# A change to a kernel

A Trainium2 kernel in raw Bass for eight cores. Each change is traced through the code before it is run; then its result is given, and at the end why.

## The inputs

From the reference program:

~~~python
D_MODEL = 2048
BATCH = 8
SEQ = 2048
DEPTH = 1
HEAD_DIM = 64
N_Q_HEADS = D_MODEL // HEAD_DIM
N_KV_HEADS = 4
GQA_GROUP = N_Q_HEADS // N_KV_HEADS
WINDOW = 128
GLA_HEADS = 4
GLA_DK = (D_MODEL // 2) // GLA_HEADS
GLA_DV = D_MODEL // GLA_HEADS
GLA_GATE_RANK = 16
GLA_GATE_NORMALIZER = 16.0
GLA_CHUNK = 64
FFN_HIDDEN = ((8 * D_MODEL // 3 + 255) // 256) * 256
RMS_EPS = 1e-6
MASK_VALUE = -1e30
IN_WIDTHS = (
    N_Q_HEADS * HEAD_DIM,
    N_KV_HEADS * HEAD_DIM,
    N_KV_HEADS * HEAD_DIM,
    GLA_HEADS * GLA_DK,
    GLA_HEADS * GLA_DK,
    GLA_HEADS * GLA_DV,
    GLA_GATE_RANK,
    GLA_HEADS * GLA_DV,
    D_MODEL,
    D_MODEL,
)
D_IN = sum(IN_WIDTHS)
kernel_name = "hybrid_swa_sink_gla_swiglu_block"
def setup_inputs(seed: int = 0) -> dict:
    key = jax.random.key(seed)
    ks = jax.random.split(key, 14)
    f32 = jnp.float32
    def normal(k, shape, scale):
        return jax.random.normal(k, shape, f32) * scale
    return {
        "x": jax.random.normal(ks[0], (BATCH, SEQ, D_MODEL), f32),
        "norm1_w": 1.0 + normal(ks[1], (DEPTH, D_MODEL), 0.02),
        "w_in": normal(ks[2], (DEPTH, D_MODEL, D_IN), D_MODEL ** -0.5),
        "gla_gate_w2": normal(ks[3], (DEPTH, GLA_GATE_RANK, GLA_HEADS * GLA_DK), GLA_GATE_RANK ** -0.5),
        "gla_gate_b": normal(ks[4], (DEPTH, GLA_HEADS * GLA_DK), 0.02),
        "attn_sinks": normal(ks[5], (DEPTH, N_Q_HEADS), 0.5),
        "gla_norm_w": 1.0 + normal(ks[6], (DEPTH, GLA_DV), 0.02),
        "w_out": normal(ks[7], (DEPTH, D_MODEL, D_MODEL), D_MODEL ** -0.5),
        "norm2_w": 1.0 + normal(ks[8], (DEPTH, D_MODEL), 0.02),
        "w_ffn_gate": normal(ks[9], (DEPTH, D_MODEL, FFN_HIDDEN), D_MODEL ** -0.5),
        "w_ffn_up": normal(ks[10], (DEPTH, D_MODEL, FFN_HIDDEN), D_MODEL ** -0.5),
        "w_ffn_down": normal(ks[11], (DEPTH, FFN_HIDDEN, D_MODEL), FFN_HIDDEN ** -0.5),
        "final_norm_w": 1.0 + normal(ks[12], (D_MODEL,), 0.02),
    }
~~~

## The kernel

This version passes the check below. Parts that the changes do not touch are left out, as marked.

~~~python
import numpy as np
import concourse.bass as bass
import concourse.mybir as mybir
from collections import deque
from concourse.bass_utils import run_bass_kernel_spmd
F32 = mybir.dt.float32
BF16 = mybir.dt.bfloat16
AF = mybir.ActivationFunctionType
ALU = mybir.AluOpType
AX = mybir.AxisListType
D = 2048
T = 2048
HT = 1024
NTL = HT // 128
KC = D // 128
FF = 5632
HC = FF // 128
DIN = 12816
O_AQ, O_AK, O_AV, O_GQ, O_GK, O_GV, O_GLR, O_GR, O_GA, O_GB = (
    0, 2048, 2304, 2560, 3584, 4608, 6656, 6672, 8720, 10768)
EPS = 1e-6
NEG = -30000.0
KB = 1024
CELLS = 8
PIECES = (8, 8, 7, 7, 7, 7)
POFF = (0, 8, 16, 23, 30, 37)
LAST = len(PIECES) - 1
FIRST = ([((O_AV, 256), (O_GLR, 16)), KC * 272], [((O_AK, 256),), KC * 256], [((O_AQ, 512),), KC * 512],
         [((O_GA, 512),), KC * 512])
class Signal:
    def __init__(self, nc, name, values, step=1):
        self.sem = nc.alloc_semaphore(name=name)
        self.name = name
        self.step = step
        self.n = 0
        self.values = values.setdefault(name, {})
        self.final = values["final"]
    def up(self, key):
        self.n += self.step
        assert not self.final or self.values[key] == self.n, (self.name, key)
        self.values[key] = self.n
        return self.sem, self.step
    def at(self, key):
        return self.values[key] if self.final else self.values.get(key, self.step)
class Queue:
    def __init__(self, engine):
        self.e = engine
        self.seen = {}
    def wait_ge(self, sig, key):
        v = sig.at(key)
        if self.seen.get(sig.name, 0) < v:
            self.e.wait_ge(sig.sem, v)
            self.seen[sig.name] = v
def sb(nc, name, off, shape, dt):
    n = 1
    for s in shape:
        n *= s
    flat = nc.alloc_sbuf_tensor_at(name, [128, n], dt, offset=off)[:, :]
    if len(shape) == 1:
        return flat
    if len(shape) == 2:
        return flat.rearrange("p (a b) -> p a b", a=shape[0])
    return flat.rearrange("p (a b c) -> p a b c", a=shape[0], b=shape[1])
NBIG, NUP, NDN = 30, HC, 4 * len(PIECES)
NHALF = NBIG + NUP + NDN
NLOADS = 2 * NHALF
def cells_of(i):
    half, n = divmod(i, NHALF)
    ring = 4 - 4 * half
    if n < NBIG:
        c = 2 * ((n + 2 * half) % 4)
        return c, c + 1
    if n < NBIG + NUP:
        return ring + (n - NBIG) % 4,
    return (ring + n - NBIG - NUP) % CELLS,
def turned_by_dma(h, t):
    return h < 3 or t < 4
def banks_of(u):
    return (0, 1, 2, 3) if u % 2 == 0 else (4, 5, 6, 7)
def make_plan():
    plan = []
    put = plan.append
# ... lines 83 to 85 left out
    def bank(pool, *freed):
        lst = pools[pool]
        b = lst[turn[pool] % len(lst)]
        turn[pool] += 1
        return b, hold(b, *freed)
    def hold(b, *freed):
        before, held[b] = held[b], freed
        return before
# ... lines 94 to 96 left out
    def load():
        i = count["load"]
        if i == NLOADS or any(cell_busy[c] for c in cells_of(i)):
            return False
        put(("load", i, sum([cell_freed[c] for c in cells_of(i)], ())))
        for c in cells_of(i):
            cell_busy[c] = True
        count["load"] = i + 1
        return True
    def take():
        i = count["take"]
        count["take"] = i + 1
        return i
    def done_with(i, key):
        free_cells(cells_of(i), key)
    def free_cells(cells, key):
        for c in cells:
            cell_busy[c], cell_freed[c] = False, (key,)
        while load():
            pass
    chain_q, side_q, par = deque(), deque(), []
    def step(q):
        while q:
            try:
                next(q[0])
                return
            except StopIteration:
                q.popleft()
    def step_all():
        for gen in list(par):
            try:
                next(gen)
            except StopIteration:
                par.remove(gen)
    def tick():
        step(chain_q)
        step(side_q)
        step_all()
    def drain_par():
        while par:
            step_all()
    def drain(q):
        while q:
            for _ in q.popleft():
                pass
    def spaced(gen):
        for _ in gen:
            yield
            yield
    def sleep(n):
        for _ in range(n):
            yield
    def turned(norm, half, t, qs):
        for q in qs:
            b, prev = bank("s", ("d_nm", ("x", norm, half, t, q)))
            put(("turn", norm, half, t, q, b, prev))
    def norm1_tile(t):
        put(("n1_sq", 0, t))
        yield
        put(("n1_sc", 0, t))
        yield
        turned(1, 0, t, range(2))
        yield
    def norm1_next():
        yield from sleep(24)
        for t in range(0, NTL, 2):
            for u in (t, t + 1):
                put(("n1_sq", 1, u))
                yield
            if t > 0:
                put(("x_mul", t - 2))
                put(("x_mul", t - 1))
            yield
            for u in (t, t + 1):
                put(("n1_sc", 1, u))
                yield
            for u in (t, t + 1):
                for q in range(4):
                    put(("x_turn", u, q))
                    yield
            yield from sleep(5)
            for u in (t + 2, t + 3):
                if u < NTL:
                    put(("x_load", 1, u))
                yield
            yield from sleep(4)
        put(("x_mul", NTL - 2))
        put(("x_mul", NTL - 1))
        yield
    def norm2_tile(half, t):
        put(("n2_sc", half, t))
        yield
        turned(2, half, t, (0, 1))
        yield
    def glr_tile(half, t):
        yield
        yield
        b, prev = bank("s", ("a_pj", ("glr", half, t)))
        put(("glr", half, t, b, prev))
        yield
    def w2_split():
        for i in range(5):
            put(("w2", i))
            yield
            if i == 0:
                yield
# ... lines 203 to 237 left out
    def gates_side(half, h):
        yield from gates_pre(half, h, 0)
        put(("gt_exp", half, h, 0))
        yield
        yield from gates_pre(half, h, 1)
    def chain_pair(half, h, t0):
        def c1(t):
            ba, pa = bank("s", ("d_ch", ("am", half, h, t)))
            bk, pk = (None, None) if turned_by_dma(h, t) else bank("s", ("a_ch", ("kt", half, h, t)))
            put(("c1", half, h, t, ba, pa, bk, pk))
        def c2(t):
            bo, po = bank("s", ("d_ch", ("G", half, h, t)))
            b0, p0 = bank("s", ("d_ch", ("S", half, h, t, 0)))
            b1, p1 = bank("s", ("d_ch", ("S", half, h, t, 1)))
            put(("c2", half, h, t, bo, po, (b0, b1), (p0, p1)))
            if turned_by_dma(h, t):
                put(("G_turn", half, h, t))
        def c3(t):
            b, p = (None, None) if turned_by_dma(h, t) else bank("s", ("d_ch", ("mT", half, h, t)))
            put(("c3", half, h, t, b, p))
# ... lines 258 to 296 left out
        def settle():
            drain(chain_q)
            gate_bank[0] = "s"
            if h == 0 and half == 0:
                put(("v_prev",))
            if h + 1 < 4:
                side_q.append(gates_side(half, h + 1))
            put(("s_init", half, h))
            put(("k_turn", half, h))
# ... lines 306 to 337 left out
    def out_projection(half):
        for n in range(4 * NTL):
# ... lines 340 to 342 left out
            if g == 0 and t == 6:
                drain(chain_q)
            b, prev = bank("m", ("d_wo", ("h", half, n)))
            put(("wo", half, n, i, b, prev))
            if t == NTL - 1:
                done_with(i, ("p_wo", (half, n)))
            if 2 <= n < 4 * NTL - 4:
                put(("wo_x", half, n + 4))
            put(("wo_add", half, n, b))
            if g == 3:
                put(("n2_sum", half, t))
            tick()
            if g == 3:
                par.append(norm2_tile(half, t))
        put(("wo_st", half, 4 * NTL - 1))
        if half == 0:
            put(("s_save", 3))
    def ffn_up(half):
        sums = range(4 * half, 4 * half + 4)
        for c in sums:
            cell_busy[c] = True
        ig, iu = take(), take()
        def classic(sub, tb):
            n = 2 * tb + sub
            bg, pg = bank("m", ("a_ff", ("s", half, n)))
            put(("fg", half, n, sub, tb, ig, bg, pg))
            tick()
            bu, pu = bank("m", ("d_ff", (half, sub, tb)))
            put(("fu", half, n, sub, tb, iu, bu, pu))
            if (sub, tb) == (1, 1):
                done_with(ig, ("p_ff", ("g", half, n)))
                done_with(iu, ("p_ff", ("u", half, n)))
            tick()
# ... lines 376 to 400 left out
        up = u % 2
# ... lines 402 to 407 left out
        def product(m, b, first):
            put(("prod", half, u, m, i, b, done[b] if first else (), first))
            if m % 2:
                tick()
        def w_sum(name):
            if u + 1 < NUP:
                put(("w_sum", half, u + 1, name))
# ... lines 415 to 435 left out
    def final_first(t):
        put(("f_sum", 0, t))
        for g in range(4):
            put(("f_ld", t, g))
            yield
        yield from sleep(2)
        for g in range(4):
            put(("f_sc", t, g))
            yield
            put(("f_st", t, g))
        yield from sleep(3)
    def scale_last():
        for g in range(3):
            put(("t_pre", g))
            yield
    def tail_last(t):
        put(("f_sum", 1, t))
        put(("t_last", t))
        yield
    def tail_tile(t):
        put(("f_sum", 1, t))
        yield
        put(("t_tile", t))
        if t in (0, 1):
            yield
            put(("t_ld", t + 2))
# ... lines 462 to 508 left out
    norm1 = [norm1_tile(t) for t in range(NTL)]
    def norm_step(t, n=1):
        if t < NTL:
            for _ in range(n):
                next(norm1[t])
# ... lines 514 to 518 left out
    for half in range(2):
        if half == 1:
            put(("w2_load",))
        put(("gnw", half))
        iv, ik = take(), take()
        if half == 0:
            norm_step(0)
            norm_step(1)
            for _ in range(3):
                load()
            norm_step(0, 2)
            norm_step(1)
        for t in range(NTL):
            if half == 0:
                norm_step(t + 2)
                norm_step(t + 1)
                norm_step(t + 2)
            b, prev = bank("m", ("a_pj", ("v", half, t)))
            put(("v", half, t, iv, b, prev))
            par.append(glr_tile(half, t))
            tick()
        for tb in range(2):
            for kp in range(2):
                b, prev = bank("m", ("d_k", (1, half, tb, kp)), ("a_pj", ("k", 0, half, tb, kp)))
                put(("k", half, tb, kp, ik, b, prev))
                tick()
# ... lines 545 to 551 left out
        for kvh in range(4):
# ... lines 553 to 579 left out
def build_program(nc, values):
    def din(name, shape):
        return nc.dram_tensor(name, list(shape), F32, kind="ExternalInput").ap()
# ... lines 583 to 598 left out
    out = nc.dram_tensor("out", [T, D], F32, kind="ExternalOutput").ap()
    hd = nc.dram_tensor("hd", [T, D], F32, kind="Internal").ap()
    w2d = nc.dram_tensor("w2d", [96, 1024], BF16, kind="Internal").ap()
    sd = nc.dram_tensor("sd", [4, 128, 1024], F32, kind="Internal").ap()
# ... lines 603 to 609 left out
    def at(off, shape, dt):
        n = 4 if dt == F32 else 2
        for s in shape:
            n *= s
        assert off + n <= 212736, (off, shape)
        names[0] += 1
        return off, n, names[0], shape, dt
    def alloc(name, off, shape, dt):
        off, _, i, shape, dt = at(off, shape, dt)
        return sb(nc, "%s%d" % (name, i), base + off, shape, dt)
    identb = alloc("identb", 0, [128], BF16)
    nw = alloc("nw", 256, [2, KC], F32)
# ... lines 622 to 626 left out
    ssb = alloc("ssb", 1280, [64], F32)
# ... lines 628 to 635 left out
    XO = C0 + 64 * KB
    X = alloc("X", XO, [KC, HT], BF16)
    MT = XO + 32 * KB
# ... lines 639 to 643 left out
    kT = [alloc("kT", M0 + o_ * KB, [HT], BF16) for o_ in (44, 46, 36, 38)]
# ... lines 645 to 690 left out
    xs = [dict([(n, alloc("xs", C0 + (32 * h + 8 + 8 * j) * KB, [8, 512], BF16)) for j, n in enumerate("ABC")],
               D=xq[0, 1], E=xq[1, 0]) for h in range(2)]
# ... lines 693 to 696 left out
    fnw_sb = alloc("fnw_sb", W0 + 8 * KB, [D], F32)
    xn0 = [alloc("xn", M0 + o_ * KB, [D], BF16) for o_ in (0, 4, 12, 16, 20, 24, 28, 32)]
    cst_tmp = alloc("cst_tmp", W0, [4, 128], F32)
    tail = [alloc("tail", C0 + 2 * KB * q, [512], F32) for q in range(8)]
    ps = [nc.alloc_psum_tensor("ps%d" % i, [128, 512], F32) for i in range(3)]
    psS = nc.alloc_psum_tensor("psS", [128, 4, 512], F32)
    ps += [psS[:, i, :] for i in range(4)]
    ps.append(nc.alloc_psum_tensor("ps7", [128, 512], F32))
    sview = psS[:, :, :].rearrange("p b (c k) -> p (b c) k", c=2)
    def turned8(b):
        return ps[b][:, :].bitcast(BF16).rearrange("p (a b) -> p a b", a=8)
    def turned_view(b):
        return ps[b][:, 0:256].bitcast(BF16).rearrange("p (a b) -> p a b", a=4)
    def flat(ap):
        return ap.rearrange("p a b -> p (a b)")
    def col(j):
        return stat[:, j:j + 1]
    def norm_cols(norm, t):
        j = {1: 0, 2: 24, "f": 48, "g": 72}[norm] + 3 * t
        return col(j), col(j + 1), col(j + 2)
    def xbuf(half, t):
        return xn0[t] if half == 0 else xnr[t % 2]
    def hview(half, t, g):
        r0 = half * HT + t * 128
        return hd[r0:r0 + 128, g * 512:(g + 1) * 512]
    def oview(half, t, g):
        r0 = half * HT + t * 128
        return out[r0:r0 + 128, g * 512:(g + 1) * 512]
# ... lines 725 to 730 left out
        for kvh in range(1, 4):
# ... lines 732 to 747 left out
    def weights(i):
        c = cells_of(i)
        return wsl[c[0] // 2] if len(c) == 2 else wcl[c[0]]
    def slot_cols(i, n):
        return weights(i)[:, 0:KC * n].rearrange("p (k c) -> p k c", k=KC)
    def w_quarter(i, r, c):
        return slot_cols(i, 256)[:, 8 * r:8 * r + 8, 128 * c:128 * c + 128]
    def w_extra(half, u, name):
        return wx[half][(3 * u + "ADE".index(name)) % 4]
    def ff_load(half, u):
        return half * NHALF + NBIG + u
    def sig(name, step=1):
        return Signal(nc, name, values, step)
    def dsig(name):
        return Signal(nc, name, values, 16)
    p_tr, p_pj, p_at, p_ch, p_wo, p_ff, p_dn = [sig(s) for s in (
        "p_tr", "p_pj", "p_at", "p_ch", "p_wo", "p_ff", "p_dn")]
    a_nm, a_pj, a_at, a_gt, a_gl, a_ch, a_wo, a_ff, a_dn, a_fin = [sig(s) for s in (
        "a_nm", "a_pj", "a_at", "a_gt", "a_gl", "a_ch", "a_wo", "a_ff", "a_dn", "a_fin")]
    d_c, d_nm, d_k, d_at, d_w2, d_gt, d_gl, d_ch, d_wo, d_ff, d_dn, d_fin, d_xs, d_ws = [sig(s) for s in (
        "d_c", "d_nm", "d_k", "d_at", "d_w2", "d_gt", "d_gl", "d_ch", "d_wo", "d_ff", "d_dn", "d_fin", "d_xs", "d_ws")]
    g_rs_, g_sp, g_sg, g_at, g_mi, g_gb, g_ch, g_ff, g_fin = [sig(s) for s in (
        "g_rs", "g_sp", "g_sg", "g_at", "g_mi", "g_gb", "g_ch", "g_ff", "g_fin")]
# ... lines 771 to 791 left out
    def tensor_program(pe):
        on = Queue(pe)
        def bank_free(prev):
            for s, key in prev:
                on.wait_ge(signals[s], key)
        def loaded(i):
            on.wait_ge(l_w[cells_of(i)[0]], (i, len(loads[i]) - 1))
        def group(o, lhs, rhs, n=KC):
            for k in range(n):
                ins = pe.matmul(o, lhsT=lhs(k), rhs=rhs(k), start=k == 0, stop=k == n - 1)
            return ins
        def turned4(tv, src, n=4):
            for j in range(n):
                ins = pe.transpose(out=tv[:, j, :], in_=src(j), identity=identb)
            return ins
        def feat(i, c0, tb, b, n=512):
            w = slot_cols(i, n)
            return group(ps[b][:, :], lambda k: w[:, k, c0:c0 + 128], lambda k: X[:, k, tb * 512:(tb + 1) * 512])
        def tok(i, n, t, b):
            w = slot_cols(i, n)
            return group(ps[b][:, 0:n], lambda k: X[:, k, t * 128:(t + 1) * 128], lambda k: w[:, k, 0:n])
        def x_block(norm, half, tb):
            for t in range(tb * 4, tb * 4 + 4):
                on.wait_ge(d_nm, ("x", norm, half, t, 1))
        for kind, *st in plan:
            if kind == "turn":
                norm, half, t, q, b, prev = st
                src = xbuf(half, t) if norm == 1 else hb[t]
                on.wait_ge(d_c, "cst")
                on.wait_ge(d_nm, ("sc", norm, half, t))
                bank_free(prev)
                turned4(turned8(b), lambda j: src[:, (q * 8 + j) * 128:(q * 8 + j + 1) * 128], 8).then_inc(
                    *p_tr.up((norm, half, t, q)))
            elif kind == "v":
                half, t, i, b, prev = st
                loaded(i)
                on.wait_ge(d_nm, ("x", 1, half, NTL - 1 if half else t, 1))
                bank_free(prev)
                tok(i, 272, t, b).then_inc(*p_pj.up(("v", half, t)))
            elif kind == "glr":
                half, t, b, prev = st
                on.wait_ge(g_sp, (half, t, 4))
                bank_free(prev)
                pe.transpose(out=turned_view(b)[0:96, 0, :], in_=gst[t % 4], identity=identb).then_inc(
                    *p_tr.up(("glr", half, t)))
            elif kind == "k":
# ... lines 838 to 847 left out
            elif kind == "at_score":
# ... lines 849 to 855 left out
                    on.wait_ge(g_mi, "k_prev")
                bank_free(prev)
                for pr in range(4):
                    for hf in range(2):
                        hs = slice(hf * 64, hf * 64 + 64)
                        o = ps[3 + hf * 2 + pr // 2]
                        c0 = (pr % 2) * 256
                        q = a_q[tb][hs, pr, n * 128:(n + 1) * 128]
                        if gb > 0:
                            ins = pe.matmul(o[:, c0:c0 + 256], lhsT=q, rhs=kT[kvh][hs, (gb - 1) * 128:(gb + 1) * 128],
                                            start=True, stop=True)
                        else:
                            if half == 1:
                                pe.matmul(o[:, c0:c0 + 128], lhsT=q, rhs=kprev[hs, kvh, :], start=True, stop=True)
                            ins = pe.matmul(o[:, c0 + 128:c0 + 256], lhsT=q, rhs=kT[kvh][hs, 0:128], start=True,
                                            stop=True)
                ins.then_inc(*p_at.up(("score", half, i)))
            elif kind == "at_pv":
                half, i, prev = st
                kvh, tb, n = i // 8, i // 4 % 2, i % 4
# ... lines 876 to 885 left out
                for j, (v, p) in enumerate(blocks):
                    for hf in range(2):
                        ins = pe.matmul(ps[7][hf * 64:hf * 64 + 64, :], lhsT=v, rhs=p[:, hf * 4:hf * 4 + 4, :],
                                        start=j == 0, stop=j == len(blocks) - 1)
                ins.then_inc(*p_at.up(("pv", half, i)))
            elif kind == "gt_mm":
                half, h, tb, dk, b, prev = st
# ... lines 893 to 898 left out
                pe.matmul(ps[b][:, :], lhsT=w2S[0:96, h * 256 + dk * 128:h * 256 + (dk + 1) * 128],
                          rhs=glrS[0:96, tb * 512:(tb + 1) * 512], start=True, stop=True).then_inc(
                    *p_ch.up(("gt", half, h, tb, dk)))
            elif kind in ("gq", "gk"):
# ... lines 903 to 911 left out
            elif kind == "c1":
# ... lines 913 to 916 left out
                for dk in range(2):
                    ins = pe.matmul(ps[ba][:, 0:128], lhsT=ki[:, dk, cs], rhs=qd[:, dk, cs], start=dk == 0,
                                    stop=dk == 1)
                ins.then_inc(*p_ch.up(("att", half, h, t)))
                if not turned_by_dma(h, t):
                    bank_free(pk)
# ... lines 923 to 1005 left out
    def scalar_program(act):
        on = Queue(act)
        on.wait_ge(d_c, "pconst")
        act.activation(out=ssb[:, 0:1], in_=pconst[:, 0:1], func=AF.Square).then_inc(*a_nm.up("table"))
        for kind, *st in plan:
# ... lines 1011 to 1201 left out
            elif kind == "dn_ev":
# ... lines 1203 to 1208 left out
                act.activation(out=junk[t % 3], in_=dst, func=AF.Square,
                               accum_out=ssb[:, 32 + t * 4 + g:32 + t * 4 + g + 1]).then_inc(*a_dn.up((half, n)))
            elif kind == "t_last":
                t, = st
                r = norm_cols("f", t)[2]
                on.wait_ge(g_rs_, ("f", 1, t))
                for g in (0, 1):
                    if g == 0:
# ... lines 1217 to 1219 left out
    def vector_program(dve):
        on = Queue(dve)
        tt, stt, ts = dve.tensor_tensor, dve.scalar_tensor_tensor, dve.tensor_scalar
        def out_rows(half, hc):
            if half == 1 and hc >= 36:
                for j in range(4):
                    on.wait_ge(s_f[j], NTL - 1)
        for kind, *st in plan:
            if kind == "init":
                dve.memset(pconst, -0.5).then_inc(*d_c.up("pconst"))
                on.wait_ge(l_c[1], 0)
                for j, dst in enumerate((identb, tri, trip, triq)):
                    ins = dve.tensor_copy(out=dst, in_=cst_tmp[:, j, :])
                ins.then_inc(*d_c.up("cst"))
            elif kind == "n1_sc":
                half, t = st
                on.wait_ge(g_rs_, (1, half, t))
                b = xbuf(half, t)
                ts(out=b, in0=b, scalar1=norm_cols(1, t)[2], scalar2=None, op0=ALU.mult).then_inc(
                    *d_nm.up(("sc", 1, half, t)))
            elif kind == "n2_sc":
                half, t = st
                on.wait_ge(a_wo, ("h", half, 3 * NTL + t))
                on.wait_ge(g_rs_, (2, half, t))
                ts(out=hb[t], in0=hb[t], scalar1=norm_cols(2, t)[2], scalar2=None, op0=ALU.mult).then_inc(
                    *d_nm.up(("sc", 2, half, t)))
            elif kind == "turn":
                norm, half, t, q, b, prev = st
                on.wait_ge(p_tr, (norm, half, t, q))
                on.wait_ge(l_c[0 if norm == 1 else 2], 0)
                w = nw[:, norm - 1, q * 8:(q + 1) * 8].unsqueeze(2).to_broadcast([128, 8, 128])
                tt(out=X[:, q * 8:(q + 1) * 8, t * 128:(t + 1) * 128], in0=turned8(b), in1=w,
                   op=ALU.mult).then_inc(*d_nm.up(("x", norm, half, t, q)))
            elif kind == "k":
                half, tb, kp, i, b, prev = st
                on.wait_ge(p_pj, ("k", half, tb, kp))
                for a in (0, 1):
                    if a == 1:
                        on.wait_ge(a_pj, ("k", 1, half, tb, kp))
                    dve.tensor_copy(out=kT[kp * 2 + a][0:64, tb * 512:(tb + 1) * 512],
                                    in_=ps[b][a * 64:a * 64 + 64, :]).then_inc(*d_k.up((a, half, tb, kp)))
# ... lines 1261 to 1264 left out
            elif kind == "w2":
# ... lines 1266 to 1269 left out
                if i == 1:
                    on.wait_ge(l_w2r, 0)
                    dve.tensor_copy(out=p[0], in_=w[0]).then_inc(*d_w2.up("p0"))
                    on.wait_ge(d_w2, "p0")
                    tt(out=w[1], in0=w[0], in1=p[0], op=ALU.subtract).then_inc(*d_w2.up("r1"))
                elif i == 2:
                    on.wait_ge(d_w2, "r1")
                    dve.tensor_copy(out=p[1], in_=w[1]).then_inc(*d_w2.up("p1"))
                    on.wait_ge(d_w2, "p1")
                    tt(out=w[0], in0=w[1], in1=p[1], op=ALU.subtract).then_inc(*d_w2.up("r2"))
                elif i == 3:
                    on.wait_ge(d_w2, "r2")
                    dve.tensor_copy(out=p[2], in_=w[0]).then_inc(*d_w2.up("p2"))
                    on.wait_ge(l_c[5], 0)
                    ts(out=o, in0=p[0], scalar1=w2m[0:96, 0:1], scalar2=None, op0=ALU.mult).then_inc(*d_w2.up("o0"))
                elif i == 4:
                    on.wait_ge(d_w2, "o0")
                    stt(out=o, in0=p[1], scalar=w2m[0:96, 1:2], in1=o, op0=ALU.mult, op1=ALU.add).then_inc(
                        *d_w2.up("o1"))
                    on.wait_ge(d_w2, "o1")
                    stt(out=o, in0=p[2], scalar=w2m[0:96, 2:3], in1=o, op0=ALU.mult, op1=ALU.add).then_inc(
                        *d_w2.up("w2"))
            elif kind == "at_score":
# ... lines 1293 to 1296 left out
                mq = triq.bitcast(mybir.dt.uint16).unsqueeze(1).to_broadcast([128, 8, 128])
                dve.copy_predicated(a_sel, mq, sview[:, :, 128:256]).then_inc(*d_at.up(("sel", half, i)))
                on.wait_ge(d_at, ("sel", half, i))
                dve.tensor_reduce(out=sm[:, 0, :], in_=a_sel, axis=AX.X, op=ALU.max).then_inc(
                    *d_at.up(("max", half, i)))
                on.wait_ge(d_k, ("sink", half))
# ... lines 1303 to 1380 left out
            elif kind == "gr":
                half, h, t, i, b, prev = st
                rs = g_rs[t % 4]
                on.wait_ge(a_gl, ("r", half, h, t))
                stt(out=rs, in0=g_tmp[t % 2], scalar=1.0, in1=ps[b][:, :], op0=ALU.add, op1=ALU.mult).then_inc(
                    *d_gl.up(("r", half, h, t)))
            elif kind == "gb":
# ... lines 1388 to 1390 left out
                on.wait_ge(d_gl, ("r", half, h, t))
                stt(out=rs, in0=g_tmp[t % 2], scalar=1.0, in1=rs, op0=ALU.add, op1=ALU.mult).then_inc(
                    *d_gl.up(("b", half, h, t)))
            elif kind == "c1":
# ... lines 1395 to 1398 left out
            elif kind == "c2":
                half, h, t, bo, po, bu, pu = st
                on.wait_ge(a_gt, ("c", half, h, t // 4))
                for dk in range(2):
                    S = Sst[h % 2][:, dk, :]
# ... lines 1404 to 1407 left out
                    stt(out=S, in0=ps[bu[dk]][:, :], scalar=g_sc[h % 2][:, 1, dk, t:t + 1], in1=g_S2[dk], op0=ALU.mult,
                        op1=ALU.add).then_inc(*d_ch.up(("S", half, h, t, dk)))
                on.wait_ge(g_rs_, ("g", half, h, t))
                on.wait_ge(g_gb, (half, h, t))
                stt(out=g_G[t % 2], in0=ps[bo][:, :], scalar=norm_cols("g", t % 4)[2], in1=g_rs[t % 4], op0=ALU.mult,
                    op1=ALU.mult).then_inc(*d_ch.up(("G", half, h, t)))
            elif kind == "c3":
                half, h, t, b, prev = st
                mv = mT[:, h * 4:(h + 1) * 4, t * 128:(t + 1) * 128]
                if not turned_by_dma(h, t):
                    on.wait_ge(p_ch, ("G", half, h, t))
                    G = turned_view(b)
                else:
                    on.wait_ge(x_G[t % 2], (half, h, t))
                    G = g_GT[t % 2]
                tt(out=mv, in0=G, in1=mv, op=ALU.add).then_inc(*d_ch.up(("mT", half, h, t)))
            elif kind == "x_mul":
                t, = st
                xv = X[:, :, t * 128:(t + 1) * 128]
                on.wait_ge(x_n[t % 2], (t, 3))
                tt(out=xv, in0=xv, in1=nw[:, 0, :].unsqueeze(2).to_broadcast([128, KC, 128]), op=ALU.mult).then_inc(
                    *d_nm.up(("x", 1, 1, t, 1)))
            elif kind == "wo_add":
                half, n, b = st
                on.wait_ge(p_wo, (half, n))
                on.wait_ge(l_h[n % 8], ("x", half, n))
                tt(out=hw[n % 8], in0=ps[b][:, :], in1=hw[n % 8], op=ALU.add).then_inc(*d_wo.up(("h", half, n)))
            elif kind == "fu":
                half, n, sub, tb, i, b, prev = st
                on.wait_ge(p_ff, ("u", half, n))
                on.wait_ge(a_ff, ("s", half, n))
                if half == 0:
                    on.wait_ge(s_S[0], 2)
                    on.wait_ge(s_S[1], 3)
                tt(out=ffT[:, sub, tb * 512:(tb + 1) * 512], in0=ps[b][:, :], in1=silu[n % 3], op=ALU.mult).then_inc(
                    *d_ff.up((half, sub, tb)))
            elif kind == "x_sum":
                half, name = st
                for t in range(4 if name == "C" else NTL):
                    on.wait_ge(d_nm, ("x", 2, half, t, 1))
                on.wait_ge(p_wo, (half, 4 * NTL - 1))
                if name == "E":
                    on.wait_ge(p_ff, ("u", half, 1))
                    on.wait_ge(d_xs, (half, "C"))
                elif name == "D":
                    on.wait_ge(p_ff, ("u", half, 3))
                    on.wait_ge(d_xs, (half, "B"))
                q0, q1 = {"A": ((0, 0), (1, 1)), "B": ((0, 1), (1, 1)), "C": ((0, 0), (1, 0)), "D": ((0, 1), (0, 0)),
                          "E": ((1, 0), (1, 1))}[name]
                tt(out=xs[half][name], in0=xq[q0], in1=xq[q1], op=ALU.subtract if name in "DE" else ALU.add).then_inc(
                    *d_xs.up((half, name)))
            elif kind == "w_sum":
# ... lines 1460 to 1471 left out
                tt(out=dst, in0=w_quarter(i, *q0), in1=w_quarter(i, *q1),
                   op=ALU.subtract if name in "BC" else ALU.add).then_inc(*d_ws.up((half, u, name)))
            elif kind == "u_z":
                half, u, b = st
# ... lines 1476 to 1492 left out
            elif kind == "u_f":
# ... lines 1494 to 1496 left out
                on.wait_ge(d_ff, ("d", half, u))
                tt(out=y, in0=y, in1=ps[b][:, :], op=ALU.add).then_inc(*d_ff.up(("f", half, u)))
            elif kind == "u_e":
                half, u, b = st
# ... lines 1501 to 1554 left out
            elif kind == "t_last":
                t, = st
                r = norm_cols("f", t)[2]
                on.wait_ge(g_rs_, ("f", 1, t))
                on.wait_ge(g_fin, 2)
                y = yX[:, 3, 1536:2048]
# ... lines 1561 to 1564 left out
    def gpsimd_program(pool):
        on = Queue(pool)
        tt, ts, copy = pool.tensor_tensor, pool.tensor_scalar, pool.tensor_copy
        def rstd(cols, n, f, key):
            ss, mean, r = cols
            ts(out=mean, in0=ss, scalar1=f / n, scalar2=f * EPS, op0=ALU.mult, op1=ALU.add).then_inc(
                *g_rs_.up(("mean",) + key))
            on.wait_ge(d_c, "pconst")
            on.wait_ge(g_rs_, ("mean",) + key)
            tt(out=r, in0=mean, in1=pconst[:, 0:1], op=ALU.pow).then_inc(*g_rs_.up(key))
        for kind, *st in plan:
            if kind == "x_load":
# ... lines 1577 to 1586 left out
            elif kind == "load":
# ... lines 1588 to 1590 left out
                for p, (how, c0, c1, src) in enumerate(loads[i]):
                    if how == "cols":
                        dst = slot_cols(i, 512)[:, :, c0:c1]
                    else:
                        dst = weights(i)[:, c0:c1]
                        if len(src.shape) == 3:
                            dst = dst.rearrange("p (k c) -> p k c", k=src.shape[1])
                    pool.dma_start(out=dst, in_=src).then_inc(*l_w[cells_of(i)[0]].up((i, p)))
            elif kind == "n1_sq":
                half, t = st
                on.wait_ge(a_nm, (half, t))
                rstd(norm_cols(1, t), D, 1.0, (1, half, t))
            elif kind == "n2_sum":
                half, t = st
                pair, s0 = ssb[:, t * 4:t * 4 + 2], norm_cols(2, t)[0]
                on.wait_ge(a_wo, ("sq", half, 3 * NTL + t))
                tt(out=pair, in0=pair, in1=ssb[:, t * 4 + 2:t * 4 + 4], op=ALU.add).then_inc(
                    *g_rs_.up(("pair", half, t)))
                on.wait_ge(g_rs_, ("pair", half, t))
                tt(out=s0, in0=ssb[:, t * 4:t * 4 + 1], in1=ssb[:, t * 4 + 1:t * 4 + 2], op=ALU.add).then_inc(
                    *g_rs_.up(("sum", half, t)))
                on.wait_ge(g_rs_, ("sum", half, t))
                rstd(norm_cols(2, t), D, 1.0, (2, half, t))
            elif kind == "f_sum":
                half, t = st
                on.wait_ge(d_fin, ("sum", half, t))
                rstd(norm_cols("f", t), D, 1.0, ("f", half, t))
            elif kind == "v":
                half, t, i, b, prev = st
                s_ = gst[t % 4]
                z, r1 = gr[t % 4][:, 0, 0:16], gr[t % 4][:, 1, 0:16]
                on.wait_ge(a_pj, ("z", half, t))
                if t >= 4:
                    on.wait_ge(p_tr, ("glr", half, t - 4))
                copy(out=s_[:, 0:48].rearrange("p (a b) -> p a b", a=3),
                     in_=z.unsqueeze(1).to_broadcast([128, 3, 16])).then_inc(*g_sp.up((half, t, 0)))
                on.wait_ge(g_sp, (half, t, 0))
                tt(out=r1, in0=z, in1=s_[:, 0:16], op=ALU.subtract).then_inc(*g_sp.up((half, t, 1)))
                on.wait_ge(g_sp, (half, t, 1))
                copy(out=s_[:, 48:80].rearrange("p (a b) -> p a b", a=2),
                     in_=r1.unsqueeze(1).to_broadcast([128, 2, 16])).then_inc(*g_sp.up((half, t, 2)))
                on.wait_ge(g_sp, (half, t, 2))
                tt(out=z, in0=r1, in1=s_[:, 48:64], op=ALU.subtract).then_inc(*g_sp.up((half, t, 3)))
# ... lines 1634 to 1643 left out
            elif kind == "k_prev":
                on.wait_ge(d_k, (1, 0, 1, 1))
                on.wait_ge(a_pj, ("k", 0, 0, 1, 1))
                for kk in range(4):
                    ins = copy(out=kprev[:, kk, :], in_=kT[kk][:, HT - 128:HT])
                ins.then_inc(*g_mi.up("k_prev"))
            elif kind == "v_prev":
                on.wait_ge(a_pj, ("v", 0, NTL - 1))
                copy(out=vprev, in_=vT[:, NTL - 1, :].rearrange("p (a b) -> p a b", a=4)).then_inc(*g_mi.up("v_prev"))
            elif kind == "g":
# ... lines 1654 to 1657 left out
                ts(out=a_sg[tb][:, pr, :], in0=a_tmp[pr % 2], scalar1=0.5, scalar2=0.5, op0=ALU.mult,
                   op1=ALU.add).then_inc(*g_sg.up((half, kvh, tb, pr)))
            elif kind == "at_sum":
                half, i = st
                P = a_P[i % 3]
                on.wait_ge(d_at, ("sum", half, i))
                tt(out=P, in0=P, in1=a_sd[i % 4][:, 4, :].unsqueeze(2).to_broadcast([128, 8, 128]),
                   op=ALU.mult).then_inc(*g_at.up((half, i)))
# ... lines 1666 to 1718 left out
    def sync_program(sp):
        on = Queue(sp)
        for kind, *st in plan:
# ... lines 1722 to 1787 left out
            elif kind == "wo_x":
# ... lines 1789 to 1791 left out
                if n >= 8:
                    on.wait_ge(s_h[n % 8], ("x", half, n - 8))
                    on.wait_ge(a_wo, ("h", half, n - 8))
                else:
                    on.wait_ge(a_gt, ("c", half, 3, 1))
# ... lines 1797 to 1819 left out
                half, g, t, b = st
                n = g * NTL + t
                if not (half == 1 and (t >= 4 or g == 3)):
                    on.wait_ge(d_dn, (half, g, t))
                    sp.dma_start(out=hview(half, t, g), in_=hsl[n % 4]).then_inc(*s_h[n % 4].up(("d", half, n)))
            elif kind == "fnw":
                j, = st
                if j == 0:
                    for t in range(NTL):
                        on.wait_ge(p_tr, (2, 1, t, 1))
                else:
                    on.wait_ge(d_ff, (1, NUP - 2, 0))
                sp.dma_start(out=(fnw_a, fnw_sb)[j], in_=fnw).then_inc(*l_fn.up(j))
            elif kind == "f_ld":
                t, g = st
                on.wait_ge(s_h[(g * NTL + t) % 4], ("d", 0, g * NTL + t))
                if t > 0:
                    on.wait_ge(s_f[g], t - 1)
                sp.dma_start(out=fsl[g], in_=hview(0, t, g)).then_inc(*l_f[g].up(t))
# ... lines 1839 to 1884 left out
def build_nc():
    values = {"final": False}
    build_program(bass.Bass("TRN2", target_bir_lowering=False), values)
    values["final"] = True
    nc = bass.Bass("TRN2", target_bir_lowering=False)
    build_program(nc, values)
    return nc
def _consts():
    j = np.arange(128)[:, None]
    i = np.arange(128)[None, :]
    cst = np.zeros((128, 4, 128), np.float32)
    cst[:, 0, :] = np.eye(128, dtype=np.float32)
    cst[:, 1, :] = np.where(j <= i, 1.0, 0.0)
    cst[:, 2, :] = np.where(j > i, 1.0, 0.0)
    cst[:, 3, :] = np.where(i <= j, 1.0, 0.0)
    return cst
def _w2m():
    m = np.zeros((128, 4), np.float32)
    for blk, piece in enumerate((0, 1, 2, 0, 1, 0)):
        m[blk * 16:(blk + 1) * 16, piece] = 1.0
    return m
def _col_layout(v):
    return np.ascontiguousarray(np.asarray(v, np.float32).reshape(KC, 128).T)
def _run(w, cols):
    b = np.concatenate([w[:, c:c + n] for c, n in cols], axis=1).reshape(KC, 128, -1)
    return np.ascontiguousarray(b.transpose(1, 0, 2).reshape(128, -1))
def make_in_maps(inputs, ncores=8):
# ... lines 1912 to 1917 left out
    shared = {
# ... lines 1919 to 1929 left out
        "w2r": np.ascontiguousarray(np.tile(f(inputs["gla_gate_w2"])[0], (6, 1))),
# ... lines 1931 to 1940 left out
def kernel(**inputs):
    nc = build_nc()
    in_maps = make_in_maps(inputs, 8)
    res = run_bass_kernel_spmd(nc, in_maps, core_ids=list(range(8)))
    return np.stack([np.asarray(r["out"], dtype=np.float32) for r in res.results], axis=0)
~~~

## The check

Each version is built for the chip and then run in the instruction-level simulator with its race detector on. The run must end, and the outputs must be finite and agree with the reference within bounds. A version can fail by a data race, a semaphore race, a deadlock, NaN or inf, wrong values, a read of memory that it has not written, or a refusal by the build. The simulator fills memory that was never written with NaN and refuses most reads of bytes that still belong to an earlier tile. The race detector takes semaphore waits and drains, with what follows from them, as order. Queue order serves between TensorE's matmuls and transposes, except in the row-tile case below; on another engine it does not order a compute instruction's write after an earlier compute instruction's read, whatever the distance. It also counts as data races, when nothing orders them, two engines on one PSUM bank and 32-partition quadrant, reads included; two matmuls from different row tiles of one tiling mode into one bank and quadrant; and two Pool instructions in which different Q7 cores both read or both write the same 16 partitions, the cores being counted from each operand's start partition. A wait on an engine's compute instruction covers its earlier compute instructions. Most reads of SBUF or PSUM bytes last written under another tensor's name are refused, padding included.

## Change 1, to the kernel above

~~~diff
--- before.py
+++ after.py
@@ -155,7 +155,7 @@
         yield
         put(("n1_sc", 0, t))
         yield
-        turned(1, 0, t, range(2))
+        turned(1, 0, t, range(4))
         yield
     def norm1_next():
         yield from sleep(24)
@@ -184,9 +184,13 @@
         put(("x_mul", NTL - 1))
         yield
     def norm2_tile(half, t):
+        put(("n2_sum", half, t))
+        yield
         put(("n2_sc", half, t))
         yield
         turned(2, half, t, (0, 1))
+        yield
+        turned(2, half, t, (2, 3))
         yield
     def glr_tile(half, t):
         yield
@@ -349,8 +353,6 @@
             if 2 <= n < 4 * NTL - 4:
                 put(("wo_x", half, n + 4))
             put(("wo_add", half, n, b))
-            if g == 3:
-                put(("n2_sum", half, t))
             tick()
             if g == 3:
                 par.append(norm2_tile(half, t))
@@ -527,12 +529,10 @@
             for _ in range(3):
                 load()
             norm_step(0, 2)
-            norm_step(1)
         for t in range(NTL):
             if half == 0:
                 norm_step(t + 2)
-                norm_step(t + 1)
-                norm_step(t + 2)
+                norm_step(t + 1, 2)
             b, prev = bank("m", ("a_pj", ("v", half, t)))
             put(("v", half, t, iv, b, prev))
             par.append(glr_tile(half, t))
@@ -703,8 +703,6 @@
     ps += [psS[:, i, :] for i in range(4)]
     ps.append(nc.alloc_psum_tensor("ps7", [128, 512], F32))
     sview = psS[:, :, :].rearrange("p b (c k) -> p (b c) k", c=2)
-    def turned8(b):
-        return ps[b][:, :].bitcast(BF16).rearrange("p (a b) -> p a b", a=8)
     def turned_view(b):
         return ps[b][:, 0:256].bitcast(BF16).rearrange("p (a b) -> p a b", a=4)
     def flat(ap):
@@ -812,7 +810,7 @@
             return group(ps[b][:, 0:n], lambda k: X[:, k, t * 128:(t + 1) * 128], lambda k: w[:, k, 0:n])
         def x_block(norm, half, tb):
             for t in range(tb * 4, tb * 4 + 4):
-                on.wait_ge(d_nm, ("x", norm, half, t, 1))
+                on.wait_ge(d_nm, ("x", norm, half, t, 3))
         for kind, *st in plan:
             if kind == "turn":
                 norm, half, t, q, b, prev = st
@@ -820,12 +818,12 @@
                 on.wait_ge(d_c, "cst")
                 on.wait_ge(d_nm, ("sc", norm, half, t))
                 bank_free(prev)
-                turned4(turned8(b), lambda j: src[:, (q * 8 + j) * 128:(q * 8 + j + 1) * 128], 8).then_inc(
+                turned4(turned_view(b), lambda j: src[:, (q * 4 + j) * 128:(q * 4 + j + 1) * 128]).then_inc(
                     *p_tr.up((norm, half, t, q)))
             elif kind == "v":
                 half, t, i, b, prev = st
                 loaded(i)
-                on.wait_ge(d_nm, ("x", 1, half, NTL - 1 if half else t, 1))
+                on.wait_ge(d_nm, ("x", 1, half, NTL - 1 if half else t, 3))
                 bank_free(prev)
                 tok(i, 272, t, b).then_inc(*p_pj.up(("v", half, t)))
             elif kind == "glr":
@@ -862,8 +860,10 @@
                         c0 = (pr % 2) * 256
                         q = a_q[tb][hs, pr, n * 128:(n + 1) * 128]
                         if gb > 0:
-                            ins = pe.matmul(o[:, c0:c0 + 256], lhsT=q, rhs=kT[kvh][hs, (gb - 1) * 128:(gb + 1) * 128],
-                                            start=True, stop=True)
+                            for r in (0, 64):
+                                k0 = (gb - 1) * 128 + r
+                                ins = pe.matmul(o[r:r + 64, c0 + r:c0 + r + 192], lhsT=q[:, r:r + 64],
+                                                rhs=kT[kvh][hs, k0:k0 + 192], start=True, stop=True)
                         else:
                             if half == 1:
                                 pe.matmul(o[:, c0:c0 + 128], lhsT=q, rhs=kprev[hs, kvh, :], start=True, stop=True)
@@ -1227,6 +1227,7 @@
         for kind, *st in plan:
             if kind == "init":
                 dve.memset(pconst, -0.5).then_inc(*d_c.up("pconst"))
+                dve.memset(psS[:, :, :], 0.0)
                 on.wait_ge(l_c[1], 0)
                 for j, dst in enumerate((identb, tri, trip, triq)):
                     ins = dve.tensor_copy(out=dst, in_=cst_tmp[:, j, :])
@@ -1237,9 +1238,13 @@
                 b = xbuf(half, t)
                 ts(out=b, in0=b, scalar1=norm_cols(1, t)[2], scalar2=None, op0=ALU.mult).then_inc(
                     *d_nm.up(("sc", 1, half, t)))
+            elif kind == "n2_sum":
+                half, t = st
+                on.wait_ge(a_wo, ("h", half, 3 * NTL + t))
+                dve.tensor_reduce(out=norm_cols(2, t)[0], in_=ssb[:, t * 4:t * 4 + 4], axis=AX.X, op=ALU.add).then_inc(
+                    *d_nm.up(("sum", 2, half, t)))
             elif kind == "n2_sc":
                 half, t = st
-                on.wait_ge(a_wo, ("h", half, 3 * NTL + t))
                 on.wait_ge(g_rs_, (2, half, t))
                 ts(out=hb[t], in0=hb[t], scalar1=norm_cols(2, t)[2], scalar2=None, op0=ALU.mult).then_inc(
                     *d_nm.up(("sc", 2, half, t)))
@@ -1247,8 +1252,8 @@
                 norm, half, t, q, b, prev = st
                 on.wait_ge(p_tr, (norm, half, t, q))
                 on.wait_ge(l_c[0 if norm == 1 else 2], 0)
-                w = nw[:, norm - 1, q * 8:(q + 1) * 8].unsqueeze(2).to_broadcast([128, 8, 128])
-                tt(out=X[:, q * 8:(q + 1) * 8, t * 128:(t + 1) * 128], in0=turned8(b), in1=w,
+                w = nw[:, norm - 1, q * 4:(q + 1) * 4].unsqueeze(2).to_broadcast([128, 4, 128])
+                tt(out=X[:, q * 4:(q + 1) * 4, t * 128:(t + 1) * 128], in0=turned_view(b), in1=w,
                    op=ALU.mult).then_inc(*d_nm.up(("x", norm, half, t, q)))
             elif kind == "k":
                 half, tb, kp, i, b, prev = st
@@ -1426,7 +1431,7 @@
                 xv = X[:, :, t * 128:(t + 1) * 128]
                 on.wait_ge(x_n[t % 2], (t, 3))
                 tt(out=xv, in0=xv, in1=nw[:, 0, :].unsqueeze(2).to_broadcast([128, KC, 128]), op=ALU.mult).then_inc(
-                    *d_nm.up(("x", 1, 1, t, 1)))
+                    *d_nm.up(("x", 1, 1, t, 3)))
             elif kind == "wo_add":
                 half, n, b = st
                 on.wait_ge(p_wo, (half, n))
@@ -1444,7 +1449,7 @@
             elif kind == "x_sum":
                 half, name = st
                 for t in range(4 if name == "C" else NTL):
-                    on.wait_ge(d_nm, ("x", 2, half, t, 1))
+                    on.wait_ge(d_nm, ("x", 2, half, t, 3))
                 on.wait_ge(p_wo, (half, 4 * NTL - 1))
                 if name == "E":
                     on.wait_ge(p_ff, ("u", half, 1))
@@ -1602,14 +1607,7 @@
                 rstd(norm_cols(1, t), D, 1.0, (1, half, t))
             elif kind == "n2_sum":
                 half, t = st
-                pair, s0 = ssb[:, t * 4:t * 4 + 2], norm_cols(2, t)[0]
-                on.wait_ge(a_wo, ("sq", half, 3 * NTL + t))
-                tt(out=pair, in0=pair, in1=ssb[:, t * 4 + 2:t * 4 + 4], op=ALU.add).then_inc(
-                    *g_rs_.up(("pair", half, t)))
-                on.wait_ge(g_rs_, ("pair", half, t))
-                tt(out=s0, in0=ssb[:, t * 4:t * 4 + 1], in1=ssb[:, t * 4 + 1:t * 4 + 2], op=ALU.add).then_inc(
-                    *g_rs_.up(("sum", half, t)))
-                on.wait_ge(g_rs_, ("sum", half, t))
+                on.wait_ge(d_nm, ("sum", 2, half, t))
                 rstd(norm_cols(2, t), D, 1.0, (2, half, t))
             elif kind == "f_sum":
                 half, t = st
@@ -1826,7 +1824,7 @@
                 j, = st
                 if j == 0:
                     for t in range(NTL):
-                        on.wait_ge(p_tr, (2, 1, t, 1))
+                        on.wait_ge(p_tr, (2, 1, t, 3))
                 else:
                     on.wait_ge(d_ff, (1, NUP - 2, 0))
                 sp.dma_start(out=(fnw_a, fnw_sb)[j], in_=fnw).then_inc(*l_fn.up(j))
~~~

### Trace

1. Hunks in order.
- `norm1_tile`: `turned` covers q 0..3 instead of 0..1.
- `norm2_tile`: adds an `n2_sum` step and a second pair of turns. `out_projection` loses its own `n2_sum`.
- Main loop: the norm-1 stepping is rearranged.
- `turned8` is removed. Turns use `turned_view`, four blocks per bank in 256 fp32 columns.
- `x_block`, `v`, `x_mul`, `x_sum`: key `("x", ..., 1)` becomes `3`. `fnw` waits on p_tr q 3.
- `at_score`, gb > 0: one M=128, N=256 matmul becomes two with M=64, N=192.
- `init`: adds a memset of `psS`, which is banks 3..6.
- DVE gains `n2_sum` (a reduce of four ssb columns). `n2_sc` loses its a_wo wait. Pool's `n2_sum` keeps only `rstd`.

2. Norm-1 stepping. The generator stops after sq, after sc and after the turns. The prologue gives sq0, sq1, sc0, turns of 0. Trip t=0 gives sq2, sc1, turns of 1, then `v` 0. Trip t=3 gives sq5, sc4, turns of 4, `v` 3. Trip t=6 skips sq8 and gives sc7, turns of 7. Trip t=7 does nothing. Each generator gets exactly three `next` calls, so no StopIteration escapes, and every tile's turns precede its `v` in the plan. This closes.

3. Turn indices. PE reads `src[:, (q*4+j)*128 : ...]`, so q=3, j=3 ends at column 2048. DVE writes `X[:, q*4:(q+1)*4, ...]`, and q=3 ends at 16 = KC. The weight is `nw[..., 12:16]` broadcast to [128, 4, 128], matching `turned_view`. Four bf16 blocks are 512 elements, or 1 KiB of a 2 KiB bank. Pairs are aligned with unit step, the form in which the Trainium skill says a 2-byte transpose lands each element at its own address. Each q takes its own bank from pool "s", freed by `("d_nm", ("x", norm, half, t, q))`. That key is raised once by the DVE `turn`, and the next holder waits for it through `prev`. DVE raises q=0..3 in order, so waiting for q=3 covers the others.

4. Renamed keys. In half 1, norm 1, only `x_mul` raises the x key, now `("x", 1, 1, t, 3)`. The `v` line asks for `(1, 1, 7, 3)` and `x_block` for `3`; both exist. A surviving use of `1` for norm 1, half 1 would be a missing key at the second build; the printed lines hold none. For `fnw`, q=3 is the last transpose of hb[t], so every read precedes the load.

5. Score operands. Here `q` is [64, 128] on partitions hf*64..+64, and `q[:, r:r+64]` is [64, 64]. The moving slice starts at `(gb-1)*128 + r`. At gb=1, r=0 it is 0..192; at gb=4, r=64 it is 448..640; at gb=7, r=64 it is 832..1024, exactly HT. Outputs are rows r..r+64, columns c0+r..c0+r+192. With c0=256, r=64 the end is 512, one bank. Row starts 0 and 64 are legal column-tile positions, and K=64 at start 0 or 64 is a legal row tile.

6. Do two row tiles share a bank? The bank is `3 + hf*2 + pr//2`: hf=0 uses 3 and 4, hf=1 uses 5 and 6. The row tile follows hf alone, so within a score they never meet. The r=0 and r=64 matmuls differ by column tile and write quadrants 0,1 and 2,3. Each has start and stop, so a cleared bit loses no pending sum. `then_inc` stays on the last matmul, and the Trainium skill says matmuls complete in program order.

7. Which scores are now missing? Rows 0..63 lack own-block columns 64..127 (offsets 192..255); rows 64..127 lack previous-block columns 0..63. The mask `triq` is 1 where column <= row. `copy_predicated` takes the own block, `sview[:, :, 128:256]`, only there. For row 63 the largest own column used is 63, which is written. For row 64, columns 0..64 come from the own block, so the unwritten previous columns 0..63 are replaced. For row 127, all 128 come from the own block. The first fill of `a_sel` is left out, but this mask fits a previous-block fill. The maximum is taken over `a_sel` after the selection, so stale scores do not enter it.

8. Are the unwritten bytes still read, and were they ever written? A whole-block read touches them. `dve.memset(psS[:, :, :], 0.0)` writes all four banks, and `ps[3..6]` and `sview` are views of the same `psS`, so the name matches. It is an fp32 write, legal from VectorE into PSUM. Later stale contents are PE results under that name.

9. Is the memset ordered with the first PE write of banks 3..6? It carries no increment, but the later identb copies raise `d_c` "cst" on the same engine, and a wait there covers earlier instructions. The first printed PE work is the turn, with `on.wait_ge(d_c, "cst")` before its transposes. ACT begins with SBUF only. No bank conflict follows.

10. The new reduce: who wrote `ssb[:, t*4:t*4+4]`? ACT's Square accumulations did. Pool formerly waited for `("sq", half, 24 + t)`; DVE now waits for `("h", half, 24 + t)`. If ACT raises "h" before the Square, the reduce races with its fourth column. ACT's `wo_add` is left out. Printed evidence: the old `n2_sc` waited for "h" in addition to g_rs, which already followed "sq". That wait was needed only if "h" came later. `wo_x` also releases hw[n % 8] on "h". Both suit "sq" first, "h" last, though this is not proof.

11. Removed wait in `n2_sc`. DVE's own `n2_sum` of the same tile waited for "h" earlier in the plan, so hb[t] is complete. g_rs supplies the scale. Pool waits for `("sum", 2, half, t)` before reading column 0. The half-1 reduce overwrites that column after DVE passed the half-0 g_rs wait. ACT's half-1 squares wait for `d_wo` from a DVE instruction later than the half-0 reduce. Shapes are [128, 4] to [128, 1] along X, legal on DVE.

12. Could the longer `norm2_tile` deadlock the FFN? It now needs four steps. Tile 3 is appended after the tick of n=27; ticks 28..31 give sum, sc and both turn pairs, so tb 0 is ready. Tile 7 is appended after tick 31 and needs four more. `classic` ticks twice. The printed `x_sum` waits fit n = 2*tb + sub taken 0, 1, 2, 3, so two tb=0 calls give four ticks before tb=1 reads tiles 4..7. That is just enough even without `drain_par`. The call order and the placing of `x_sum` A and B are left out; one placed within those ticks would make DVE wait for its own later turn.

13. Weighing. No certain fault appears. Two possibilities remain behind omitted lines: the order of "h" and "sq" (a race), and an `x_sum` placed before the last turns (a deadlock). The printed waits speak against the first, and the tick count fits against the second. The riskiest new access is the read of unwritten score columns, closed by the `psS` memset ahead of "cst" and by `triq`. The forecast is that it passes.

Verdict before the run: it passes the check (chance of passing: 79 in 100).

### Result

The version passed the check. It also gave the right result on a Trainium2 chip.

## Why change 1 passed

A near version read memory that it had not written, or went out of bounds:

~~~text
RuntimeError: Attempt to read data for psum tensor psS (id: 4) accessed memory that's partially uninitialized
~~~

From that version to this one:

~~~diff
--- before.py
+++ after.py
@@ -1228,4 +1228,5 @@
             if kind == "init":
                 dve.memset(pconst, -0.5).then_inc(*d_c.up("pconst"))
+                dve.memset(psS[:, :, :], 0.0)
                 on.wait_ge(l_c[1], 0)
                 for j, dst in enumerate((identb, tri, trip, triq)):
~~~

The riskiest point is `at_score` for gb > 0. The old matmul wrote 256 columns of all 128 rows. The new pair leaves two corners of each 256-column slot unwritten: rows 0..63 at offsets 192..255 and rows 64..127 at offsets 0..63.

The near version differs only by lacking `dve.memset(psS[:, :, :], 0.0)`, and the simulator stopped there on a `psS` read that was "partially uninitialized". The message names no reader. In half 0 the first score has gb = 0 and writes the own-block columns of all rows, so the missing bytes are likely in the previous-block columns, read by a line that is left out. The removal of `turned8` may share in this: its turns filled all 512 fp32 columns of a bank, those of `turned_view` fill 256, and the bank lists of the pools are not printed.

The memset writes all four banks under the name `psS`. It precedes the `identb` copies that raise `d_c` "cst", and the PE turn waits for "cst".

Initialised is not the same as correct: `triq` is 1 where column <= row. Own columns 64..127 are therefore never selected in rows 0..63, and in rows 64..127 own columns 0..63 replace the missing previous ones. The deciding rule, no read of unwritten memory, is stated in the check and shown by the message.

The trace in hindsight. The forecast was right. Steps 7 to 9 decided it: the missing corners, the mask and the memset ahead of "cst". Step 3 counted the half bank that a turn now fills but did not ask whether the old whole-bank turns had initialised `psS`. Step 7 rested on the left-out fill of `a_sel`, step 8 on an unprinted previous-block read. Step 10 guessed the order of "h" and "sq"; step 11 took an ACT wait on `d_wo` that is not printed; step 12 lacked the order of the FFN calls. The pass shows no race and no deadlock there, so both doubts named in step 13 are settled for the simulator. The correct chip result adds one good run, not a proof of order.

To carry over. When a matmul is narrowed so that it skips masked corners while a later read still spans the whole block, check that every skipped byte was written once under that tensor's name before the first read, and that the mask discards it.
